# A change to a kernel

A Trainium2 kernel in raw Bass. Each change is traced through the code before it is run; then its result is given, and at the end why.

## The inputs

From the reference program:

~~~python
D_MODEL = 1024
BATCH = 1
SEQ = 512
DEPTH = 2
POOL_GROUPS = 4
POOL_GROUP_DIM = 64
POOL_WINDOWS = (2, 4, 8, 16)
D_POOL = POOL_GROUPS * POOL_GROUP_DIM
D_CONV = 256
CONV_WIDTH = 31
N_HEADS = 8
N_KV_HEADS = 2
HEAD_DIM = 64
D_ATTN = N_HEADS * HEAD_DIM
D_KV = N_KV_HEADS * HEAD_DIM
IDX_HEADS = 8
IDX_DIM = 64
TOPK_MAX = 256
Q_BLOCK = 128
ROPE_THETA = 10000.0
N_BRANCH = 3
IN_SIZES = (D_POOL, 2 * D_CONV, D_ATTN, D_KV, D_KV, IDX_HEADS * IDX_DIM, IDX_DIM, IDX_HEADS, N_BRANCH * D_MODEL)
D_IN = sum(IN_SIZES)
D_FF = 2816
FFN_CONV_WIDTH = 3
LN_EPS = 1e-5
DEEPNORM_ALPHA = (2 * DEPTH) ** 0.25
DEEPNORM_BETA = (8 * DEPTH) ** -0.25
GRID_W = 64
CTX_LEN = 256
N_EVEN = (DEPTH + 1) // 2
N_ODD = DEPTH // 2
EPS = 1e-6
RWKV_HEAD = 64
RWKV_HEADS = (3 * D_MODEL // 4) // RWKV_HEAD
RWKV_W = RWKV_HEADS * RWKV_HEAD
LORA_W = 64
LORA_A = 64
FOUR_GROUPS = 4
FOUR_W = D_MODEL - RWKV_W
FOUR_GROUP_W = FOUR_W // FOUR_GROUPS
MIX_W = RWKV_W + FOUR_W
RWKV_GN_EPS = 64e-5
def setup_inputs(seed=0):
    out = dict(first_inputs(seed))
    for name, value in second_inputs(seed + 1).items():
        if name != "x":
            out[name + "_2"] = value
    return out
def setup_inputs(seed=0):
    import zlib
    import numpy as np
    out = dict(_drawn_inputs(seed))
    spreads = {}
    factors = {'b_in': 4.073,
     'conv_dw_b': 5.036,
     'conv_ln_g': 8.0,
     'conv_ln_b': 8.0,
     'ffn_dw_b': 4.527,
     'ev_w2_2': 5.599,
     'ev_lnx_b_2': 4.477}
    for name, (base, spread) in spreads.items():
        noise = np.random.default_rng([zlib.crc32(name.encode()), seed]).standard_normal(out[name].shape)
        drawn = base * np.exp(spread * noise) if base else spread * noise
        out[name] = __import__('jax').numpy.asarray(drawn.astype(out[name].dtype))
    for name, factor in factors.items():
        out[name] = (out[name] * factor).astype(out[name].dtype)
    return out
~~~

## The kernel

This version passes the check below. Parts that the changes do not touch are left out, as marked.

~~~python
import math
from contextlib import ExitStack, contextmanager
import numpy as np
import concourse.bass as bass
from concourse import mybir
F32 = mybir.dt.float32
F32R = mybir.dt.float32r
I32 = mybir.dt.int32
ALU = mybir.AluOpType
ACT = mybir.ActivationFunctionType
AX_X = mybir.AxisListType.X
P = 128
# ... lines 13 to 17 left out
POOL_TAIL = max(POOL_WINDOWS)
# ... lines 19 to 27 left out
CTX = 256
T2 = CTX + L
GRID_W = 64
RW_HEADS = 12
RW_PAIRS = RW_HEADS // 2
RWKV_W = RW_HEADS * 64
# ... lines 34 to 39 stand in the diff
PICKED = -3.0e38
FUTURE = -2.0e38
MASKED = -1.0e30
ROUND = 12582912.0
TWO_PI_1 = 6.28125
TWO_PI_2 = float(np.float32(np.round((2 * math.pi - TWO_PI_1) * 2**22) / 2**22))
TWO_PI_3 = 2 * math.pi - TWO_PI_1 - TWO_PI_2
PI_IN = 3.1415925
def const_table():
    eye = np.eye(P)
# ... lines 50 to 76 left out
        for half in range(2):
# ... lines 78 to 86 left out
    t["lane"] = cls
    t["pick_pair"] = np.zeros((P, 2 * RW_HEADS - 2))
    t["pick_pair"][:64, RW_HEADS - 2] = t["pick_pair"][64:, RW_HEADS - 1] = 1.0 / 64
    t["pick_head"] = np.zeros((P, 2 * RET_HEADS - 1))
    t["pick_head"][:, RET_HEADS - 1] = 1.0 / P
    s, q = p[:, None] % 64, np.arange(64)[None, :]
# ... lines 93 to 102 stand in the diff
    t["dft_ch"] = np.concatenate([bd(np.cos(ang)), bd(np.sin(ang))], 1) / 8.0
    rc = np.stack([np.arange(L) // GRID_W, np.arange(L) % GRID_W], -1).astype(np.float32)
    inv = (np.float32(10000.0) ** (-np.arange(0, 64, 2, dtype=np.float32) / np.float32(64)))
    axial = (rc[:, :, None] * inv).reshape(L, 64)
    axial = np.concatenate([axial, axial], 1).T
    t["axial_cos"], t["axial_sin"] = np.cos(axial), np.sin(axial)
    widths, at = {}, 0
    for name, a in t.items():
        widths[name] = (at, a.shape[1])
        at += a.shape[1]
    return np.concatenate([a for a in t.values()], 1).astype(np.float32), widths
# ... lines 114 to 134 left out
CONSTS, CONST_AT = const_table()
class Used:
    sems, held, turn = [], None, 0
# ... lines 138 to 144 left out
    sems = []
# ... lines 146 to 157 left out
    Used.sems, Used.held = sems, ctx
# ... lines 159 to 164 left out
    Used.sems, Used.held = [], None
class Chain:
    def __init__(self, engine, sem):
        self.engine, self.sem, self.count = engine, sem, 0
# ... lines 169 to 172 left out
def cols(ap, at, n=1):
# ... lines 174 to 180 left out
    for view, row, at in vectors:
# ... lines 182 to 188 left out
def load_columns(nc, rows, columns, psum, ident, vectors):
# ... lines 190 to 192 left out
    def transfer(engine, start):
        engine.wait_ge(rows_zeroed, 1)
        for view, tile, r, at in pieces[start::2]:
            k, width = view.shape
            engine.dma_start(rows[r:r + k, tile, at:at + width], view).then_inc(rows_landed, 16)
# ... lines 198 to 217 left out
def layer_norm(nc, x, sq, stats, psum, mean_w, gain, bias, eps, silu=False, parts=None):
    K, T = x.shape[1], x.shape[2]
    mean, var = psum[:, 0:T], psum[:, 512:512 + T]
    with stage(nc, "mean_ready centered squared var_ready var_safe std_ready rstd_ready scaled result_ready rounded") as (block, sems):
# ... lines 222 to 249 left out
        def _(act):
# ... lines 251 to 255 left out
            for c in range(K):
# ... lines 257 to 259 left out
                if parts and c:
                    act.wait_ge(result_ready, c)
                    nc.scalar.activation(parts[0][:, c - 1, :], x[:, c - 1, :], ACT.Identity).then_inc(rounded, 1)
            if parts:
                act.wait_ge(result_ready, K)
                nc.scalar.activation(parts[0][:, K - 1, :], x[:, K - 1, :], ACT.Identity).then_inc(rounded, 1)
# ... lines 266 to 300 left out
class NormEnd:
    NAMES = "norm_scaled norm_shifted norm_rounded rest_dve rest_pool "
    COUNT = 5
# ... lines 304 to 306 left out
    def act(self, act):
        S, x = self.nc.scalar, self.x
        for c in range(KD + 1):
# ... lines 310 to 313 left out
            if c:
                act.wait_ge(self.shifted, c)
                S.activation(self.parts[0][:, c - 1, :], x[:, c - 1, :], ACT.Identity).then_inc(self.rounded, 1)
# ... lines 317 to 330 left out
class Ring:
    def __init__(self, nc, ctx, name, landing, width, split=2):
        sb = lambda what, n, dt: ctx.enter_context(nc.sbuf_tensor(f"{name}_{what}", [P, n, width], dt))
        self.landing, self.split = landing, split
        self.raw = sb("raw", landing, F32)[:, :, :]
        self.hi, self.lo = [], []
        if split:
            hi, lo = sb("hi", split, F32R), sb("lo", split, F32R)
            self.hi = [hi[:, i, :] for i in range(split)]
            self.lo = [lo[:, i, :] for i in range(split)]
class Ahead:
# ... lines 342 to 346 left out
        self.sems = [self.held.enter_context(nc.semaphore(f"ahead{Ahead.turn}_landed{i}")) for i in range(ring.landing)]
# ... lines 348 to 350 left out
    def width(self, i):
# ... lines 352 to 355 left out
    def lo(self, i):
# ... lines 357 to 359 left out
class Products:
    def __init__(self, nc, sems, ring, loads, groups, psum, regions, raw_tiles=(), both=(), ahead=None, pieces=1, need=None):
# ... lines 362 to 366 left out
        self.psum, self.regions, self.need = psum, regions, need
# ... lines 368 to 371 left out
        self.width = [sum(math.prod(view.shape[1:]) for _, view in parts) for parts in loads]
# ... lines 373 to 376 left out
        self.first = min(ring.split, len(self.split_tiles))
        self.sent, self.made = (n, ahead.split) if ahead else (0, 0)
# ... lines 379 to 385 left out
    def region(self, g):
        at, width = self.regions[self.region_at[g] % len(self.regions)]
# ... lines 388 to 407 left out
    def split_hi(self, act, i):
# ... lines 409 to 414 left out
        width, pieces = self.width[t], self.pieces if i == 0 else 1
# ... lines 416 to 428 left out
    def wait_lo(self, engine, i):
# ... lines 430 to 433 left out
        else:
            engine.wait_ge(self.lo_done, i - self.first + 1)
    def make_lo(self, engine, ops, i, done):
        t, pieces = self.split_tiles[i], self.pieces if i == 0 else 1
        n, width = self.ring.split, self.width[t]
# ... lines 439 to 449 left out
    def multiply(self, pe, g):
# ... lines 451 to 463 left out
        if tile in self.split_at:
            i = self.split_at[tile] % self.ring.split
            hi, lo = self.ring.hi[i], self.ring.lo[i]
# ... lines 467 to 473 left out
def block_of(at, k, n, left=0, width=None):
# ... lines 475 to 478 left out
def ffn(nc, ring, loads, groups, n_up, thirds, psum, u, cv, hidden, h, col, ahead, norm_of):
    with stage(nc, Products.names(ring, ahead) + NormEnd.NAMES + "step convolved activated multiplied rounded parted", ahead) as (block, sems):
# ... lines 481 to 502 left out
        def _(act):
# ... lines 504 to 506 left out
            def round_(i):
                act.wait_ge(multiplied, i + 1)
                nc.scalar.activation(hidden[0][:, i, :], cv[:, 2 * i % 4, :], ACT.Identity).then_inc(rounded, 1)
            norm.act(act)
            for g in range(n_up):
# ... lines 512 to 517 left out
                nc.scalar.activation(u[:, g % 2, 2:], s.region(g), ACT.Identity).then_inc(s.by_act, 1)
# ... lines 519 to 560 left out
def between(nc, pool_in, pool_w, pw, pool_y, conv, o, sq, stats, psum, mean_w, col, parts, ahead):
# ... lines 562 to 565 left out
    V, S = nc.vector, nc.scalar
    rest = lambda c, x: V.tensor_tensor(parts[1][:, c, :], x, parts[0][:, c, :].bitcast(F32), ALU.subtract)
    with stage(nc, names) as (block, sems):
# ... lines 569 to 571 left out
        def _(sp):
            for half in range(2):
                sp.dma_start(pool_w[64 * half:64 * half + 64, :, :],
                             pw.rearrange("(c h) i j -> h i c j", c=2)[half]).then_inc(pool_w_landed, 16)
# ... lines 576 to 578 left out
        def _(pe):
# ... lines 580 to 583 left out
            for c in range(2):
                for half in range(2):
                    ps = slice(64 * half, 64 * half + 64)
# ... lines 587 to 593 left out
        def _(act):
            for c in range(2):
                S.activation(parts[0][:, 4 + c, :], o[:, c, :], ACT.Identity).then_inc(o_rounded, 1)
# ... lines 597 to 599 left out
            for c in range(2, 4):
                S.activation(parts[0][:, 4 + c, :], o[:, c, :], ACT.Identity).then_inc(o_rounded, 1)
            act.wait_ge(var_safe, 1)
            S.activation(stats, stats, ACT.Sqrt).then_inc(std_ready, 1)
            for c in range(2):
                act.wait_ge(pool_scaled, c + 1)
                S.activation(parts[0][:, c, :], pool_y[:, c, :], ACT.Identity).then_inc(pool_rounded, 1)
# ... lines 607 to 610 left out
            for c in range(2):
                act.wait_ge(silu_done, c + 1)
                S.activation(parts[0][:, 2 + c, :], conv[:, c, :], ACT.Identity).then_inc(conv_rounded, 1)
# ... lines 614 to 639 left out
def merge_and_out(nc, ring, loads, groups, n_merge, psum, gates, early, y3, merged, wo_parts, h, ahead, next_tiles):
    with stage(nc, Products.names(ring, ahead) + "step opened merged rounded rested", ahead) as (block, sems):
# ... lines 642 to 660 left out
        def _(act):
# ... lines 662 to 664 left out
            def round_(m):
                act.wait_ge(merged_, m + 1)
                nc.scalar.activation(wo_parts[0](m), merged[:, m, :], ACT.Identity).then_inc(rounded, 1)
# ... lines 668 to 703 left out
def attention(nc, q, kd, qi, ki, v, wi, o, psum, common, ring, loads, groups, evacuate):
    ident = common["ident"]
    with ExitStack() as ctx:
        sb = lambda name, shape: ctx.enter_context(nc.sbuf_tensor(name, shape, F32))
# ... lines 708 to 722 left out
        with stage(nc, Products.names(ring) + names) as (block, sems):
# ... lines 724 to 726 left out
            bank = lambda b, n=512: psum[:, b * 512:b * 512 + n]
# ... lines 728 to 734 left out
            def _(pe):
                def logits(b, h, idx):
                    ps = slice(64 * (h % 2), 64 * (h % 2) + 64)
# ... lines 738 to 741 left out
                    nc.tensor.matmul(bank(idx % 2, (b + 1) * P), qi[ps, h // 2, b * P:(b + 1) * P],
                                     ki[ps, 0:(b + 1) * P], start=True, stop=True).then_inc(logits_ready, 1)
                def scores(b, h):
                    n = b * HEADS + h
                    ps = slice(64 * (h % 2), 64 * (h % 2) + 64)
# ... lines 747 to 750 left out
                    nc.tensor.matmul(bank(n % 2, (b + 1) * P), q[ps, h // 2, b * P:(b + 1) * P],
                                     kd[ps, h // 4, 0:(b + 1) * P], start=True, stop=True).then_inc(scores_ready, 1)
# ... lines 753 to 835 left out
            def _(dve):
# ... lines 837 to 839 left out
                for b in range(QB):
                    S = (b + 1) * P
                    if b:
                        for h in range(HEADS):
                            dve.wait_ge(logits_taken, idx + 1)
                            if h == 0:
                                made = nc.vector.tensor_scalar(score[:, 0:S], relu[:, idx % 2, 0:S], wi[:, b, 0:1], None, ALU.mult)
                            else:
                                made = nc.vector.scalar_tensor_tensor(score[:, 0:S], relu[:, idx % 2, 0:S], wi[:, b, h:h + 1],
# ... lines 849 to 859 left out
                        chain.then(nc.vector.tensor_copy(left_out[:, 0:P], common["masked"]))
# ... lines 861 to 880 left out
                    for n in range(2):
                        done = 2 * b + n
                        dve.wait_ge(pv_ready, done + 1)
                        nc.vector.tensor_copy(o[:, 2 * n:2 * n + 2, b * P:S],
                                              bank(6 + done % 2, 2 * P).rearrange("p (c n) -> p c n", c=2)).then_inc(o_taken, 1)
def product_stage(nc, ring, loads, groups, psum, regions, evacuate, also_pe=None, also_dve=None,
                  also_act=None, more="", raw_tiles=(), both=()):
# ... lines 888 to 919 left out
def dense(nc, offset, n_k, moving, step=256, columns=None, start=True, stop=True):
    def product(k, i, which, part):
        def issue(raw, hi, lo, region):
            at = offset + k * step
            to = region[:, columns[0]:columns[1]] if columns else region
# ... lines 925 to 930 left out
def split_chunks(nc, chunks, parts):
    with stage(nc, "rounded") as (block, sems):
        (rounded,) = sems
        @block.scalar
        def _(act):
            for c, x in enumerate(chunks):
                nc.scalar.activation(parts[0][:, c, :], x, ACT.Identity).then_inc(rounded, 1)
# ... lines 938 to 942 left out
def transpose_in(nc, x_tokens, h, psum, ident, x_dram):
    with stage(nc, "x_landed turned taken") as (block, sems):
# ... lines 945 to 960 left out
        def _(dve):
            width = x_tokens.shape[1] * P
# ... lines 963 to 966 left out
def rope_tables(nc, pos_i, rope, rope_dram, tmp, positions, inv_freq):
    with stage(nc, "positions_landed step reduced cos_arg made stored") as (block, sems):
        positions_landed, step, reduced, cos_arg, made, stored = sems
# ... lines 970 to 972 left out
        def _(sp):
            sp.dma_start(pos_i[:, :], positions.partition_broadcast(P)).then_inc(positions_landed, 16)
            sp.wait_ge(made, 2)
# ... lines 976 to 992 left out
        def _(act):
            act.wait_ge(reduced, 1)
            nc.scalar.activation(sin, a, ACT.Sin).then_inc(made, 1)
            act.wait_ge(cos_arg, 1)
            nc.scalar.activation(cos, q, ACT.Sin).then_inc(made, 1)
def first_block_layer(nc, l, w, h, parts, common, psum, rope_dram, columns):
# ... lines 999 to 1001 left out
    vectors, at = [], {}
# ... lines 1003 to 1005 left out
        at[name] = row
# ... lines 1007 to 1012 left out
        at[name] = row
        for half in range(2):
# ... lines 1015 to 1031 left out
    with ExitStack() as ctx:
        sb = lambda name, shape: ctx.enter_context(nc.sbuf_tensor(name, shape, F32))
# ... lines 1034 to 1042 left out
        with ExitStack() as inner:
# ... lines 1044 to 1065 left out
            def by_token(start, n, bias_at, kind):
                loads.append([(block_of(0, KD, n), w_in[:, :, start:start + n])])
                made = []
# ... lines 1069 to 1118 left out
            with stage(nc, names) as (block, sems):
                s = Products(nc, sems, ring, loads, groups, psum, [(512 * b, 512) for b in range(6)], (v_tile, wi_tile), pieces=4)
                rows_zeroed, rows_landed, bias_landed, rope_landed, ones_ready, columns_turned, columns_ready, turned, roped_out, step = s.more
                def transfer(engine, start):
                    engine.wait_ge(rows_zeroed, 1)
                    for view, tile, r, to in pieces[start::2]:
                        k, width = view.shape
                        engine.dma_start(rows[r:r + k, tile, to:to + width], view).then_inc(rows_landed, 16)
# ... lines 1127 to 1164 left out
                def _(dve):
# ... lines 1166 to 1202 left out
                    for i in range(2):
                        dve.wait_ge(s.by_act, s.evacuated(done_at[("pool", i)], "act"))
                        a, b = sums[:, 0, :], sums[:, 1, :]
                        for half in range(2):
                            ps = slice(64 * half, 64 * half + 64)
# ... lines 1208 to 1216 left out
                            other = sums[ps, which, 0:POOL_TAIL]
# ... lines 1218 to 1276 left out
LEVELS = (2, 4, 8, 16, 32)
# ... lines 1278 to 1280 left out
def modulation(nc, ctx, psum, fold, columns, at, mod, silu_c, w):
# ... lines 1282 to 1314 left out
    def also_dve(dve, s):
        turned, taken = s.more
        for i in range(tiles):
# ... lines 1318 to 1320 left out
            first = per_tile * (i % 6)
# ... lines 1322 to 1325 left out
def rms_norm(nc, pieces, sq, stats, psum, mean_d):
    with stage(nc, "squared sum_ready safe root scaled rstd_ready") as (block, sems):
# ... lines 1328 to 1333 left out
        lo, hi = spans[0][0], 1024
        @block.scalar
        def _(act):
            for (x, y, gain, bias, add_to), (a, b) in zip(pieces, spans):
                for c in range(KD):
                    nc.scalar.activation(sq[:, c, a - lo:b - lo], x[:, c, :], ACT.Square).then_inc(squared, 1)
            act.wait_ge(safe, 1)
            nc.scalar.activation(stats[:, 0:hi - lo], stats[:, 0:hi - lo], ACT.Sqrt).then_inc(root, 1)
# ... lines 1342 to 1357 left out
        def _(dve):
            dve.wait_ge(sum_ready, 1)
            nc.vector.tensor_scalar(stats[:, 0:hi - lo], psum[:, lo:hi], EPS2, None, ALU.add).then_inc(safe, 1)
            dve.wait_ge(root, 1)
            nc.vector.reciprocal(stats[:, 0:hi - lo], stats[:, 0:hi - lo]).then_inc(rstd_ready, 1)
            dve.wait_ge(rstd_ready, 1)
            i = 0
            for (x, y, gain, bias, add_to), (a, b) in zip(pieces, spans):
                for c in range(KD):
                    i += 1
                    nc.vector.tensor_tensor(y[:, c, :], x[:, c, :], stats[:, a - lo:b - lo], ALU.mult).then_inc(scaled, 1)
# ... lines 1369 to 1390 left out
def even_layer(nc, w, h, xc, common, psum, columns, at, mod, coef):
# ... lines 1392 to 1395 left out
    with ExitStack() as ctx:
        sb = lambda name, shape: ctx.enter_context(nc.sbuf_tensor("second_" + name, shape, F32))
        u = sb("mixed_in", [P, 20, T2])
        with ExitStack() as inner:
            sbi = lambda name, shape: inner.enter_context(nc.sbuf_tensor("second_" + name, shape, F32))
            gated = sbi("gated", [P, 10, T2])
            with ExitStack() as inner2:
# ... lines 1403 to 1408 left out
                mus = inner2.enter_context(nc.sbuf_tensor("mus", [P, 7, 20], F32))
# ... lines 1410 to 1422 left out
                with stage(nc, names) as (block, sems):
# ... lines 1424 to 1446 left out
                    def _(dve):
                        chain = Chain(dve, step_)
                        s.split_first(dve)
                        for g in range(20):
# ... lines 1451 to 1458 left out
                            for i, (dst, src, j) in enumerate(pairs):
                                made = nc.vector.scalar_tensor_tensor(dst, src, mus[:, j, g:g + 1], dst, ALU.mult, ALU.add)
                                if i < 5:
                                    chain.then(made)
                                else:
                                    made.then_inc(shifted, 1)
# ... lines 1465 to 1477 left out
def fourier(nc, gated, psum, w):
    with ExitStack() as ctx:
        sb = lambda name, shape: ctx.enter_context(nc.sbuf_tensor("second_" + name, shape, F32))
# ... lines 1481 to 1484 left out
        with stage(nc, "tables_landed by_channel taken by_token") as (block, sems):
# ... lines 1486 to 1512 left out
            def _(act):
                for i in range(12):
                    act.wait_ge(by_channel, i + 1)
                    nc.scalar.activation(z[:, i // 6, i % 6, :], psum[:, (i % 2) * 512:(i % 2) * 512 + 2 * P], ACT.Identity).then_inc(taken, 1)
            @block.vector
            def _(dve):
                for j in range(2):
                    dve.wait_ge(by_token, j + 1)
                    nc.vector.tensor_tensor(gated[:, 6 + j, :], wide(psum, 1 + j), gated[:, 8 + j, :], ALU.mult)
def halves_matmul(nc, out, lhsT, rhs, start=True, stop=True):
    for hf in range(2):
# ... lines 1524 to 1529 stand in the diff
class Recurrence:
    NAMES = "nv_ready nv_taken wau_ready wau_taken mr_ready mr_taken s_ready state_ready out_ready o_added "
    COUNT = 10
    ITEMS = ("nv", 0), ("nv", 1), ("wau", 0), ("nv", 2), ("wau", 1), ("mr", 0), ("step", 0), ("wau", 2), ("step", 1), \
            ("mr", 1), ("step", 2), ("step", 3), ("mr", 2), *(("step", k) for k in range(4, 12))
    MADE = tuple(item for item in ITEMS if item[0] != "step")
    def __init__(self, nc, sems, i, buf, psum, eye, alone=False):
        self.nc, self.i, self.d, self.buf, self.eye, self.alone = nc, i, i % 2, buf, eye, alone
# ... lines 1538 to 1546 left out
        what, k = self.ITEMS[item]
        return (4, 6)[k % 2] if what == "step" else self.MADE.index((what, k)) % 4
    def made(self, item, n):
        return self.columns(item, 4 * n).rearrange("p (c n) -> p c n", n=n)
    def s(self, k):
        return self.columns(self.ITEMS.index(("step", k)), CH)
    def slots(self, g):
        first = slot_of(self.i, self.starts[g])
        return slice(first, first + 4)
    def wait_bank(self, pe, item):
# ... lines 1557 to 1573 left out
    def pe(self, pe, item):
        what, g = self.ITEMS[item]
        b, nc = self.buf, self.nc
        if what != "step":
            self.wait_bank(pe, item)
            s0 = self.slots(g).start
        if what == "nv":
            for c in range(4):
                last = halves_matmul(nc, self.made(item, CH)[:, c, :], b.ntrk[:, s0 + c, 0:CH], b.v_tok[:, self.i // 2 % 2, self.starts[g] + c, :])
            last.then_inc(self.nv_ready, 1)
# ... lines 1584 to 1590 stand in the diff
            for c in range(4):
                last = halves_matmul(nc, self.made(item, 2 * CH)[:, c, :], b.wau[:, g, c, 0:CH], b.mats[:, s0 + c, CH:3 * CH])
            last.then_inc(self.mr_ready, 1)
        else:
            k, g = g, g // 4
            n = self.order[k]
            slot, c = slot_of(self.i, n), n - self.starts[g]
            if not self.alone or k == 0:
                self.wait_bank(pe, item)
# ... lines 1600 to 1603 left out
            else:
# ... lines 1605 to 1607 left out
                halves_matmul(nc, self.s(k), b.mr[:, g, c, CH:], b.st[:, k % 2, :], start=False, stop=True).then_inc(self.s_ready, 1)
# ... lines 1609 to 1621 left out
    def act(self, act, item):
        what, g = self.ITEMS[item]
        b, S = self.buf, self.nc.scalar
        if what == "nv":
            act.wait_ge(self.nv_ready, g + 1)
            S.activation(b.ax[:, self.slots(g), CH:], self.made(item, CH), ACT.Identity).then_inc(self.nv_taken, 1)
        elif what == "wau":
            act.wait_ge(self.wau_ready, g + 1)
            S.activation(b.wau[:, g, :, :], self.made(item, 2 * CH), ACT.Identity).then_inc(self.wau_taken, 1)
    def dve(self, dve, item):
        what, g = self.ITEMS[item]
        b, V = self.buf, self.nc.vector
        if what == "mr":
            made = self.made(item, 2 * CH)
            r = b.ar[:, self.i % 3, self.starts[g]:self.starts[g] + 4, CH:]
            dve.wait_ge(self.mr_ready, g + 1)
            V.tensor_tensor(b.mr[:, g, :, CH:], made[:, :, CH:], self.eye.unsqueeze(1).to_broadcast([P, 4, CH]), ALU.add).then_inc(self.mr_taken, 1)
            V.tensor_tensor(b.mr[:, g, :, 0:CH], made[:, :, 0:CH], r, ALU.add).then_inc(self.mr_taken, 1)
        elif what == "step":
# ... lines 1641 to 1643 left out
            if k % 4 == 3:
                g = k // 4
                o = b.o[:, self.i // 2 % 2, self.starts[g] * CH:(self.starts[g] + 4) * CH]
                dve.wait_ge(self.out_ready, g + 1)
                V.tensor_tensor(o, o, self.y, ALU.add).then_inc(self.o_added, 1)
    def due(self, place, places):
# ... lines 1650 to 1656 stand in the diff
        self.v_tok = sb("v_tok", 2, NCH, CH)
        self.wau, self.mr = sb("wau", GROUPS, 4, 2 * CH), sb("mr", GROUPS, 4, 2 * CH)
        self.st = sb("st", 2, CH)
        self.o, self.decay = sb("o", 2, T2), sb("decay", 3, NCH)
SLOTS = 2 * NCH
GROUPS = NCH // 4
def slot_of(i, j):
    return (NCH * i + j) % SLOTS
# ... lines 1665 to 1667 left out
def rwkv(nc, w, u_dram, o_dram, xc, common, psum, col, at, columns):
    passes = 2 * RW_PAIRS
    with ExitStack() as ctx:
        sb = lambda name, *shape: ctx.enter_context(nc.sbuf_tensor("second_" + name, [P, *shape], F32))
        m0, m1 = CONST_AT["upper"][0], CONST_AT["dft_ch"][0]
        masks = sb("masks", m1 - m0)
        mask = lambda name: masks[:, CONST_AT[name][0] - m0:sum(CONST_AT[name]) - m0]
        w2, lora = sb("w2", 2, RWKV_W), sb("lora", 2, T2)
        rkv = sb("rkv", 3, T2)
# ... lines 1677 to 1683 stand in the diff
        r, k0, v = rkv[:, 0, :], rkv[:, 1, :], rkv[:, 2, :]
        triple = lambda p: u_dram[:, 0:18, :].rearrange("p (s c) t -> p s c t", s=3)[:, :, p, :]
        eye = mask("eye64")
        with stage(nc, "landed tanh_ready reset_ones") as (block, sems):
            landed, tanh_ready, reset_ones = sems
# ... lines 1689 to 1710 left out
        class Terms:
            NAMES = ("w_projected a_projected sg_ready a_ready kk_ready squared norm_ready clamped root_ready sums_ready "
                     "rising exps_ready k_ready bonus_in bonus_ready step rkv_landed stored ")
            COUNT = 18
            PHASES = 12
            def __init__(self, sems, i, stores=None):
# ... lines 1717 to 1724 left out
                ar, bk = buf.ar[:, i % 3, :, :], buf.bk[:, i % 2, :, :]
# ... lines 1726 to 1728 left out
            def load(self, sp):
                if self.loads:
                    sp.dma_start(rkv[:, :, :], triple(self.p)).then_inc(self.rkv_landed, 16)
                if self.stores is not None:
                    sp.dma_start(o_dram[:, self.stores, :], buf.o[:, self.stores % 2, :]).then_inc(self.stored, 16)
# ... lines 1734 to 1836 left out
        def first_terms():
            with stage(nc, Terms.NAMES) as (block, sems):
                terms = Terms(sems, 0)
# ... lines 1840 to 1848 left out
                def _(pool):
                    for phase in range(terms.phases):
                        terms.pool(pool, phase)
                @block.vector
                def _(dve):
                    chain = Chain(dve, terms.step)
                    for phase in range(terms.phases):
                        terms.dve(dve, phase, chain)
        def products(i):
# ... lines 1858 to 1871 stand in the diff
            last_level = len(LEVELS) - 1
            UNIT_PLACES = 6
# ... lines 1874 to 1886 stand in the diff
                @block.tensor
                def _(pe):
                    def beside(place):
                        for phase in terms.due(place, PLACES):
                            terms.pe(pe, phase)
                        for item in rec.due(place, PLACES):
                            rec.pe(pe, item)
# ... lines 1894 to 1899 stand in the diff
                            if what == "v":
                                last = halves_matmul(nc, to[:, c, :], v[:, x * CH:(x + 1) * CH], eye)
                            elif what == "tok":
                                halves_matmul(nc, to[:, c, 0:CH], bk[:, x, a_], eye)
                                last = halves_matmul(nc, to[:, c, CH:], bk[:, x, r_], eye)
                            elif what == "a":
                                last = halves_matmul(nc, to[:, c, :], ar[:, x, a_], eye)
                            elif what == "kr":
                                last = halves_matmul(nc, to[:, c, :], bk[:, x, r_], ar[:, x, :])
# ... lines 1909 to 1946 stand in the diff
                    def beside(place):
                        for phase in terms.due(place, PLACES):
                            terms.act(act, phase)
                        for item in rec.due(place, PLACES):
                            rec.act(act, item)
                    for n, (g, what) in enumerate(units):
                        if by[n] == "act":
                            act.wait_ge(unit_ready, n + 1)
                            if what == "v":
                                dst = buf.v_tok[:, p % 2, starts[g]:starts[g] + 4, :]
                            elif what == "tok":
                                dst = buf.mats[:, slots(g), 2 * CH:]
# ... lines 1959 to 1964 stand in the diff
                        if n < len(rounds):
                            level, g = rounds[n]
                            act.wait_ge(y_ready, n + 1)
                            S.activation(y[:, own(g), :], bank_y(n), ACT.Identity).then_inc(y_taken, 1)
                        beside(UNIT_PLACES + n)
                @block.vector
                def _(dve):
                    chain = Chain(dve, terms.step)
                    def beside(place):
                        for phase in terms.due(place, PLACES):
                            terms.dve(dve, phase, chain)
                        for item in rec.due(place, PLACES):
                            rec.dve(dve, item)
# ... lines 1978 to 1985 stand in the diff
                            made.then_inc(taken_dve, 1)
                        for place in after_unit(n):
                            beside(place)
                    for n in range(len(rounds) + 1):
                        beside(UNIT_PLACES + n)
# ... lines 1991 to 2022 stand in the diff
        for i in range(passes):
            products(i)
        with stage(nc, "stored " + Recurrence.NAMES) as (block, sems):
            rec = Recurrence(nc, sems[1:], passes - 1, buf, psum, eye, alone=True)
            @block.tensor
            def _(pe):
                for item in range(rec.items):
                    rec.pe(pe, item)
# ... lines 2031 to 2039 left out
            def _(sp):
                sp.wait_ge(rec.o_added, GROUPS)
                sp.dma_start(o_dram[:, RW_PAIRS - 1, :], buf.o[:, (RW_PAIRS - 1) % 2, :]).then_inc(sems[0], 16)
# ... lines 2043 to 2045 left out
        sb = lambda name, shape: ctx.enter_context(nc.sbuf_tensor("second_" + name, shape, F32))
# ... lines 2047 to 2117 left out
def over_tokens(nc, offset, parts, split, step=256):
    made = []
# ... lines 2120 to 2132 left out
def odd_layer(nc, w, h, xc, common, psum, coef, lg):
    with ExitStack() as ctx:
        sb = lambda name, shape: ctx.enter_context(nc.sbuf_tensor("second_" + name, shape, F32))
# ... lines 2136 to 2206 left out
        with ExitStack() as inner:
# ... lines 2208 to 2219 left out
            with stage(nc, names) as (block, sems):
                (dist_landed, exponent, near_ready, far_ready, far_b_ready, decay_ready, scores_ready, weighted_ready,
                 o_ready, squared, mean_ready, safe, root, inverted, spread, taken, step, y_ready, rows_landed) = sems
# ... lines 2223 to 2232 left out
                def _(pe):
# ... lines 2234 to 2244 left out
                    for hd in range(RET_HEADS):
                        for c in range(6):
                            if hd + 1 < RET_HEADS:
                                score(hd + 1, c)
                            if c == 0 and hd >= 2:
                                pe.wait_ge(y_ready, hd - 1)
# ... lines 2251 to 2285 left out
                def _(dve):
# ... lines 2287 to 2313 left out
                    def gate(hd):
                        dve.wait_ge(squared, hd + 1)
                        nc.vector.tensor_tensor(y[:, hd, :], result(hd), g_[:, hd, :], ALU.mult).then_inc(y_ready, 1)
# ... lines 2317 to 2333 left out
                    dve.wait_ge(y_ready, RET_HEADS)
# ... lines 2335 to 2340 left out
def second_block(nc, w, out, h, common, psum, columns):
    with ExitStack() as ctx:
        sb = lambda name, shape: ctx.enter_context(nc.sbuf_tensor("second_" + name, shape, F32))
# ... lines 2344 to 2349 left out
        vectors, at = [], {}
# ... lines 2351 to 2363 left out
        with ExitStack() as inner:
            x_tokens = inner.enter_context(nc.sbuf_tensor("ctx_tokens", [P, 2, D], F32))
# ... lines 2366 to 2374 left out
        V, S = nc.vector, nc.scalar
# ... lines 2376 to 2426 left out
        sb = lambda name, shape, dt=F32: ctx.enter_context(nc.sbuf_tensor(name, shape, dt))
        psum = ctx.enter_context(nc.psum_tensor("psum", [P, 8 * 512], F32))
# ... lines 2429 to 2463 left out
    arrays.update(consts=CONSTS, dft_ctx=dft_ctx, dft_seq=dft_seq, retention=retention_tables(), head_rows=head_rows())
# ... lines 2465 to 2470 left out
~~~

## The check

Each version is built for the chip and then run in the instruction-level simulator with its race detector on. The run must end, and the outputs must be finite and agree with the reference within bounds. A version can fail by a data race, a semaphore race, a deadlock, NaN or inf, wrong values, a read of memory that it has not written, or a refusal by the build. The simulator fills memory that was never written with NaN and refuses most reads of bytes that still belong to an earlier tile.

## Change 1, to the kernel above

~~~diff
--- before.py
+++ after.py
@@ -34,6 +34,7 @@
 N_SHIFT = 3 * RWKV_W + 256
 CH = 64
 NCH = T2 // CH
+HB = CH // 2
 RET_HEADS = 8
 DECAY = math.exp(-0.5)
 C_POOL, C_CONV, C_Q, C_K, C_V, C_QI, C_KI, C_WI, C_GATE = 0, 256, 768, 1280, 1408, 1536, 2048, 2112, 2120
@@ -93,10 +94,14 @@
     t["upper"] = np.concatenate([s < q, s <= q], 1)
     t["lower"] = np.concatenate([s > q, s >= q], 1)
     t["eye64"] = s == q
-    for b in (1, 2, 4, 8, 16, 32):
+    s, q = p[:, None] % 32, np.arange(32)[None, :]
+    t["eye32"] = np.concatenate([s == q, s == q], 1)
+    for b in (1, 2, 4, 8, 16):
         off = (s // (2 * b) == q // (2 * b)) * (s // b != q // b)
-        t[f"up{b}"] = off * (s < q)
-        t[f"lo{b}"] = off * (s > q)
+        up, lo = off * (s < q), off * (s > q)
+        t[f"up{b}"] = np.concatenate([up, lo], 1) if b == 1 else up
+        t[f"lo{b}"] = np.concatenate([lo, up], 1) if b == 1 else lo
+    t["block"] = (p[:, None] // 32 % 2 == np.arange(2)[None, :]).astype(float)
     k64 = np.arange(64)
     ang = 2 * np.pi * np.outer(k64, k64) / 64
     bd = lambda m: np.kron(np.eye(2), m)
@@ -1524,6 +1529,16 @@
         ps = slice(64 * hf, 64 * hf + 64)
         last = nc.tensor.matmul(out[ps, :], lhsT[ps, :], rhs[ps, :], start=start, stop=stop)
     return last
+def quarters_matmul(nc, out, lhsT, rhs):
+    for j in range(4):
+        ps = slice(HB * j, HB * j + HB)
+        last = nc.tensor.matmul(out[ps, :], lhsT[ps, :], rhs[ps, :], start=True, stop=True)
+    return last
+def halves_of_chunks(nc, out, lhsT, rhs):
+    for j in range(4):
+        hf, at = slice(64 * (j // 2), 64 * (j // 2) + 64), slice(HB * (j % 2), HB * (j % 2) + HB)
+        last = nc.tensor.matmul(out[HB * j:HB * j + HB, :], lhsT[hf, at], rhs[hf, at], start=True, stop=True)
+    return last
 def group_starts(d):
     order = chunk_order(d)
     return [min(order[4 * g:4 * g + 4]) for g in range(GROUPS)]
@@ -1584,7 +1599,7 @@
         elif what == "wau":
             pe.wait_ge(self.nv_taken, g + 1)
             for c in range(4):
-                last = halves_matmul(nc, self.made(item, 2 * CH)[:, c, :], b.wb[:, s0 + c, 0:CH], b.ax[:, s0 + c, :])
+                last = halves_matmul(nc, self.made(item, 2 * CH)[:, c, :], b.wb[:, s0 + c, :], b.ax[:, s0 + c, :])
             last.then_inc(self.wau_ready, 1)
         elif what == "mr":
             pe.wait_ge(self.wau_taken, g + 1)
@@ -1650,7 +1665,7 @@
         return range(self.items * place // places, self.items * (place + 1) // places)
 class Operands:
     def __init__(self, sb):
-        self.ntrk, self.wb = sb("ntrk", SLOTS, 2 * CH), sb("wb", SLOTS, 2 * CH)
+        self.ntrk, self.wb = sb("ntrk", SLOTS, 2 * CH), sb("wb", SLOTS, CH)
         self.mats = sb("mats", SLOTS, 4 * CH)
         self.ax = sb("ax", SLOTS, 2 * CH)
         self.ar, self.bk = sb("ar", 3, NCH, 2 * CH), sb("bk", 2, NCH, 2 * CH)
@@ -1677,7 +1692,7 @@
         reset, sg, cum, a, kk, e1, e2, e3, tmp = (sb(n, T2) for n in "reset sg cum a kk e1 e2 e3 tmp".split())
         k = sg
         buf = Operands(sb)
-        y, off = sb("y", NCH, CH), sb("off", 2, 4, CH)
+        y, off, mt, wc = sb("y", NCH, HB), sb("off", 2, 4, HB), sb("mt", NCH, HB), sb("wc", NCH, CH)
         omka = sb("omka", RW_PAIRS)
         V, S, PE, G = nc.vector, nc.scalar, nc.tensor, nc.gpsimd
         by_chunk = lambda x: x.rearrange("p (n t) -> p n t", t=CH)
@@ -1858,14 +1873,17 @@
             p, d = divmod(i, 2)
             ar, bk, starts = buf.ar[:, i % 3, :, :], buf.bk[:, i % 2, :, :], group_starts(d)
             pair_mask = "upper" if d == 0 else "lower"
-            pre_t, pre_f = ("up", "lo") if d == 0 else ("lo", "up")
+            pre_t = "up" if d == 0 else "lo"
+            first, other = (0, 1) if d == 0 else (1, 0)
+            half = lambda hf, j: slice(64 * hf + HB * j, 64 * hf + HB * j + HB)
+            columns_of = lambda j: slice(HB * j, HB * j + HB)
             over = lambda name: mask(name).unsqueeze(1).to_broadcast([P, 4, mask(name).shape[1]])
             bank = lambda b, n: psum[:, b * 512:b * 512 + 4 * n].rearrange("p (c n) -> p c n", n=n)
-            kinds = (["v"] if d == 0 else []) + ["tok", "kr", "br", "a", "m"]
+            kinds = (["v"] if d == 0 else []) + ["tok", "kr", "br", "a", "blocks"]
             units = [(g, what) for g in range(GROUPS) for what in kinds]
             by = ["act" if what in ("v", "tok", "a") else "dve" for _, what in units]
             taken_by = lambda n, who: by[:n + 1].count(who)
-            width = {"v": CH, "tok": 2 * CH, "kr": 2 * CH, "br": 2 * CH, "a": CH, "m": CH}
+            width = {"v": CH, "tok": 2 * CH, "kr": 2 * CH, "br": 2 * CH, "a": CH, "blocks": CH}
             slots = lambda g: slice(slot_of(i, starts[g]), slot_of(i, starts[g]) + 4)
             own = lambda g: slice(4 * g, 4 * g + 4)
             rounds = [(level, g) for level in range(len(LEVELS)) for g in range(GROUPS)]
@@ -1874,13 +1892,13 @@
             PLACES = UNIT_PLACES + len(rounds) + 1
             after_unit = lambda n: range(UNIT_PLACES * n // len(units), UNIT_PLACES * (n + 1) // len(units))
             BANKS = 4
-            bank_y, bank_w = lambda n: bank(n % 2, CH), lambda n: bank(2 + n % 2, 2 * CH)
-            names = "unit_ready taken_act taken_dve wt_scaled wt_begun wf_begun masked y_ready y_taken w_ready w_added "
+            bank_y, bank_w = lambda n: bank(n % 2, HB), lambda n: bank(2 + n % 2, CH)
+            names = "unit_ready taken_act taken_dve blocks_copied w_begun widened masked y_ready y_taken w_ready w_added last_copied "
             with stage(nc, names + Terms.NAMES + Recurrence.NAMES) as (block, sems):
-                (unit_ready, taken_act, taken_dve, wt_scaled, wt_begun, wf_begun, masked, y_ready, y_taken, w_ready,
-                 w_added) = sems[:11]
-                terms = Terms(sems[11:11 + Terms.COUNT], i + 1, p - 1 if d == 1 and p else None)
-                rec = Recurrence(nc, sems[11 + Terms.COUNT:], i - 1, buf, psum, eye)
+                (unit_ready, taken_act, taken_dve, blocks_copied, w_begun, widened, masked, y_ready, y_taken, w_ready,
+                 w_added, last_copied) = sems[:12]
+                terms = Terms(sems[12:12 + Terms.COUNT], i + 1, p - 1 if d == 1 and p else None)
+                rec = Recurrence(nc, sems[12 + Terms.COUNT:], i - 1, buf, psum, eye)
                 @block.sync
                 def _(sp):
                     terms.load(sp)
@@ -1894,6 +1912,8 @@
                     for n, (g, what) in enumerate(units):
                         if n >= BANKS:
                             pe.wait_ge(taken_act if by[n - BANKS] == "act" else taken_dve, taken_by(n - BANKS, by[n - BANKS]))
+                            if units[n - BANKS][1] == "blocks":
+                                pe.wait_ge(blocks_copied, units[n - BANKS][0] + 1)
                         to = bank(n % BANKS, width[what])
                         for c in range(4):
                             x, a_, r_ = starts[g] + c, slice(0, CH), slice(CH, 2 * CH)
@@ -1909,38 +1929,49 @@
                             elif what == "br":
                                 last = halves_matmul(nc, to[:, c, :], bk[:, x, a_], ar[:, x, :])
                             else:
-                                last = halves_matmul(nc, to[:, c, :], ar[:, x, a_], bk[:, x, a_])
+                                halves_of_chunks(nc, to[:, c, 0:HB], bk[:, x, a_], ar[:, x, a_])
+                                last = halves_of_chunks(nc, to[:, c, HB:], ar[:, x, a_], bk[:, x, a_])
                         last.then_inc(unit_ready, 1)
                         for place in after_unit(n):
                             beside(place)
                     pe.wait_ge(taken_act, by.count("act"))
                     pe.wait_ge(taken_dve, by.count("dve"))
+                    pe.wait_ge(blocks_copied, GROUPS)
                     for n in range(len(rounds) + 1):
                         if n < len(rounds):
                             level, g = rounds[n]
-                            pe.wait_ge(masked, n + 1)
+                            if level < last_level:
+                                pe.wait_ge(masked, n + 1)
                             if level == 0:
-                                pe.wait_ge(wf_begun, g + 1)
-                                pe.wait_ge(wt_begun, g + 1)
+                                pe.wait_ge(w_begun, g + 1)
                             else:
                                 pe.wait_ge(w_added, n - 2)
                             if n >= 2:
                                 pe.wait_ge(y_taken, n - 1)
                             for c in range(4):
-                                last = halves_matmul(nc, bank_y(n)[:, c, :], off[:, n % 2, c, :], buf.wb[:, slots(g).start + c, CH:])
+                                x = own(g).start + c
+                                if level < last_level:
+                                    last = quarters_matmul(nc, bank_y(n)[:, c, :], off[:, n % 2, c, :], wc[:, x, HB:])
+                                else:
+                                    for hf in range(2):
+                                        last = PE.matmul(bank_y(n)[half(hf, other), c, :], buf.mats[half(hf, first), slots(g).start + c, columns_of(other)],
+                                                         wc[half(hf, first), x, HB:], start=True, stop=True)
                             last.then_inc(y_ready, 1)
                         beside(UNIT_PLACES + n)
                         if n:
                             level, g = rounds[n - 1]
-                            s0 = slots(g).start
                             pe.wait_ge(y_taken, n)
                             if n > 2:
                                 pe.wait_ge(w_added, n - 2)
                             for c in range(4):
-                                wt, y_ = buf.wb[:, s0 + c, 0:CH], y[:, own(g).start + c, :]
-                                last = halves_matmul(nc, bank_w(n)[:, c, 0:CH], y_, wt)
+                                wt, y_ = wc[:, own(g).start + c, 0:HB], y[:, own(g).start + c, :]
                                 if level < last_level:
-                                    last = halves_matmul(nc, bank_w(n)[:, c, CH:], wt, y_)
+                                    quarters_matmul(nc, bank_w(n)[:, c, 0:HB], y_, wt)
+                                    last = quarters_matmul(nc, bank_w(n)[:, c, HB:], wt, y_)
+                                else:
+                                    for hf in range(2):
+                                        last = PE.matmul(bank_w(n)[half(hf, first), c, 0:HB], y_[half(hf, other), :], wt[half(hf, other), :],
+                                                         start=True, stop=True)
                             last.then_inc(w_ready, 1)
                 @block.scalar
                 def _(act):
@@ -1959,6 +1990,9 @@
                             else:
                                 dst = buf.ax[:, slots(g), 0:CH]
                             S.activation(dst, bank(n % BANKS, width[what]), ACT.Identity).then_inc(taken_act, 1)
+                        elif what == "blocks":
+                            act.wait_ge(unit_ready, n + 1)
+                            S.activation(mt[:, own(g), :], bank(n % BANKS, CH)[:, :, 0:HB], ACT.Identity).then_inc(blocks_copied, 1)
                         for place in after_unit(n):
                             beside(place)
                     for n in range(len(rounds) + 1):
@@ -1978,8 +2012,8 @@
                     for n, (g, what) in enumerate(units):
                         if by[n] == "dve":
                             dve.wait_ge(unit_ready, n + 1)
-                            if what == "m":
-                                made = V.tensor_tensor(buf.wb[:, slots(g), CH:], bank(n % BANKS, CH), over(pre_f + "1"), ALU.mult)
+                            if what == "blocks":
+                                made = V.tensor_tensor(wc[:, own(g), :], bank(n % BANKS, CH), over(pre_t + "1"), ALU.mult)
                             else:
                                 dst = buf.ntrk[:, slots(g), :] if what == "kr" else buf.mats[:, slots(g), 0:2 * CH]
                                 made = V.tensor_tensor(dst, bank(n % BANKS, 2 * CH), over(pair_mask), ALU.mult)
@@ -1991,32 +2025,41 @@
                         if n:
                             level, g = rounds[n - 1]
                             dve.wait_ge(w_ready, n)
-                            n_cols = 2 * CH if level < last_level else CH
-                            w_ = buf.wb[:, slots(g), 0:n_cols]
-                            V.tensor_tensor(w_, w_, bank_w(n)[:, :, 0:n_cols], ALU.add).then_inc(w_added, 1)
+                            if level < last_level:
+                                w_ = wc[:, own(g), :]
+                                V.tensor_tensor(w_, w_, bank_w(n), ALU.add).then_inc(w_added, 1)
+                            else:
+                                dve.wait_ge(widened, 2 * g + 2)
+                                for hf in range(2):
+                                    V.tensor_copy(buf.wb[half(hf, first), slots(g), columns_of(other)], bank_w(n)[half(hf, first), :, 0:HB])\
+                                        .then_inc(last_copied, 1)
                 @block.gpsimd
                 def _(pool):
                     def off_diagonal(n):
                         level, g = rounds[n]
                         if n >= 2:
                             pool.wait_ge(y_ready, n - 1)
-                        G.tensor_tensor(off[:, n % 2, :, :], buf.mats[:, slots(g), 0:CH], over(f"{pre_t}{LEVELS[level]}"), ALU.mult)\
+                        G.tensor_tensor(off[:, n % 2, :, :], mt[:, own(g), :], over(f"{pre_t}{LEVELS[level]}"), ALU.mult)\
                             .then_inc(masked, 1)
+                    def widen(g):
+                        pool.wait_ge(w_added, GROUPS * (last_level - 1) + g + 1)
+                        for j in range(2):
+                            G.tensor_scalar(buf.wb[:, slots(g), columns_of(j)], wc[:, own(g), 0:HB], mask("block")[:, j:j + 1], None, ALU.mult)\
+                                .then_inc(widened, 1)
                     for g in range(GROUPS):
-                        pool.wait_ge(taken_dve, taken_by(len(kinds) * (g + 1) - 3, "dve"))
-                        G.tensor_tensor(buf.wb[:, slots(g), 0:CH], buf.mats[:, slots(g), 0:CH], over(pre_t + "1"), ALU.mult).then_inc(wt_scaled, 1)
-                        pool.wait_ge(wt_scaled, g + 1)
-                        G.tensor_tensor(buf.wb[:, slots(g), 0:CH], buf.wb[:, slots(g), 0:CH], over("eye64"), ALU.add).then_inc(wt_begun, 1)
                         pool.wait_ge(taken_dve, taken_by(len(kinds) * (g + 1) - 1, "dve"))
-                        G.tensor_tensor(buf.wb[:, slots(g), CH:], buf.wb[:, slots(g), CH:], over("eye64"), ALU.add).then_inc(wf_begun, 1)
+                        G.tensor_tensor(wc[:, own(g), :], wc[:, own(g), :], over("eye32"), ALU.add).then_inc(w_begun, 1)
                         if g < 2:
+                            pool.wait_ge(blocks_copied, g + 1)
                             off_diagonal(g)
                     for place in range(UNIT_PLACES):
                         for phase in terms.due(place, PLACES):
                             terms.pool(pool, phase)
                     for n in range(len(rounds) + 1):
-                        if 2 <= n < len(rounds):
+                        if 2 <= n < GROUPS * last_level:
                             off_diagonal(n)
+                        elif GROUPS * last_level <= n < len(rounds):
+                            widen(rounds[n][1])
                         for phase in terms.due(UNIT_PLACES + n, PLACES):
                             terms.pool(pool, phase)
         first_terms()
~~~

### Trace

1. The hunks, in diff order.
   - Constants: `HB = 32`. `eye32` is added, the level masks shrink to 32 columns (64 for `up1`/`lo1`), the 32-level masks go, and `block` [P,2] is added.
   - Helpers: `quarters_matmul` and `halves_of_chunks` are added.
   - `Recurrence` "wau": it reads `b.wb[:, s0 + c, :]`, and `wb` shrinks to [SLOTS, 64].
   - Buffers: `y`, `off`, `mt` are 32 wide; `wc` is [NCH, 64].
   - Units: "m" becomes "blocks". Banks 0-1 carry `bank_y`, banks 2-3 `bank_w`.
   - Semaphores: `blocks_copied`, `w_begun`, `widened` and `last_copied` are new. `sems[:11]` becomes `sems[:12]`.
   - PE: unit products, quarter rounds, and a special last level.
   - ACT: copies a "blocks" bank to `mt`.
   - DVE: writes `wc`, adds while below the last level, and copies to `wb` at the last level.
   - Pool: adds `eye32`, runs `off_diagonal` below the last level, then `widen`.

2. Sizes. `T2 = CTX + L` with CTX 256 and SEQ 512 gives 768, so NCH = 12 and GROUPS = 3. `ITEMS` agrees: steps 0 to 11 and g from 0 to 2. `LEVELS` has five entries, `last_level` = 4, and there are 15 rounds, 0 to 14. The last level is rounds 12, 13 and 14. The PE loop runs n = 0 to 15.

3. Are the masks built and sliced correctly? `masks` spans "upper" to "dft_ch", and every new name is inserted between them. The widths are 128+128+64+64+128+8·32+2 = 770, against 1088 before. `eye32` is 64 wide and matches `wc[:, own(g), :]`; `up2` to `up16` are 32 wide and match `off`. `block` is 1 where the partition's 32-block parity equals j. `over(pre_t + "1")` for d=1 is `[lo, up]`, matching wc = [transposed form | plain form]. Sound.

4. Semaphore unpacking. The `names` prefix has twelve words: unit_ready, taken_act, taken_dve, blocks_copied, w_begun, widened, masked, y_ready, y_taken, w_ready, w_added, last_copied. The offsets are 12. They agree.

5. Are the quarter products legal and right? Row and column starts are 0, 32, 64 and 96, which the Trainium skill's TensorE page allows as tile positions. `halves_of_chunks` for j=1 takes rows 0-63 and columns 32-63 of both operands, into partitions 32-63: the second diagonal block. Each quadrant of a bank is fed from one row tile within a unit, and no group accumulates, so `start=True` clearing written-bits costs nothing.

6. Last-level algebra, d=0: first=0, other=1. y at partitions 32-63 is Mt01ᵀ·Wf00. The next product, y_ᵀ·wt on partitions 32-63, writes Wt00·Mt01·Wt11 to partitions 0-31. DVE copies that to `wb` rows 0-31, columns 32-63. That is the missing block. For d=1 the indices swap and the lower block results. ACT copies all four quadrants of `bank_y`; the quadrants not rewritten hold values from rounds 10 and 11, written and finite, and are not used afterwards. Closed.

7. `widen`: Pool waits `w_added` ≥ 3·3+g+1 = 10, 11, 12 for g = 0, 1, 2. Those are the adds of rounds 9, 10, 11, the last for each group. DVE waits `widened` ≥ 2g+2 before overwriting the off block: 2, 4, 6. Pool reaches `widen` at n = 12, 13, 14, once each. Values agree. The two `widen` writes touch separate column halves.

8. "blocks" readers. ACT runs `pe`-gated `act.wait_ge(unit_ready, n + 1)` and reads `bank(n % BANKS, CH)[:, :, 0:HB]`. DVE waits on the same value and reads all of that bank. PE reuse of the bank waits for both `taken_dve` and `blocks_copied`, so write-after-read is closed. But does anything order the two readers against each other? No printed wait does. The Trainium skill's PSUM page counts ScalarE-read with VectorE-read on one bank and quadrant as a collision. This depends on the two reads overlapping in time, and it moves no bytes in a conventional race. It stays as a possible fault.

9. Pool start: `taken_by(len(kinds) * (g + 1) - 1, "dve")` includes the "blocks" unit, so `wc` is written before `eye32` is added. `off_diagonal(g)` for g<2 follows `blocks_copied` ≥ g+1. Round 2 runs later without its own `blocks_copied` wait, but it waits `y_ready` ≥ 1, and PE issues round 0 only after `pe.wait_ge(blocks_copied, GROUPS)`. Closed.

10. Counting `masked`: 12 increments, rounds 0 to 11. The PE wait on n+1 is guarded by `level < last_level`, so its maximum is 12. Closed.

11. Counting `w_added`. Its only increment is DVE's `V.tensor_tensor(w_, w_, bank_w(n), ALU.add).then_inc(w_added, 1)`, now inside `if level < last_level`. DVE performs it for n-1 = 0 to 11: twelve increments. The last-level branch increments `last_copied` instead, twice per round. The ACT and Pool lines never increment `w_added`.

12. PE waits on it. First branch, level above 0: `pe.wait_ge(w_added, n - 2)`. At n=3 it asks 1; at n=12, 10; at n=14, 12. All are reachable. Second branch, left as it was: `if n > 2:` then `pe.wait_ge(w_added, n - 2)`. At n=4 it asks 2; at n=13, 11; at n=14, 12, met by round 11's add. At n=15, handling round 14, it asks 13.

13. Can 13 be reached? Rounds 12, 13 and 14 add nothing to `w_added`, so it ends at 12. PE stops before round 14's products, `w_ready` stays at 14, and DVE at n=15 waits for `w_ready` ≥ 15. Neither can advance. This happens in the first `products(0)` stage, on every schedule and independent of data.

14. Weighing. The algebra, the masks and `widen` hold. The double read of a "blocks" bank in step 8 comes earlier in time but is only possible, depending on overlap and on whether a read pair is reported. The wait for 13 against a total of 12 is certain, so a hang is the forecast, with a bank conflict as the lesser alternative.

Verdict before the run: it deadlocks (chance of passing: 2 in 100).

### Result

The version failed with a data race.

~~~text
PsumBankConflict: PSUM bank conflict (core 0): Activation READ(psum) and the earlier DVE READ(psum) both use PSUM bank 1, partitions 0-31, and nothing orders them: the earlier instruction is DVE instruction #1708 and engine Activation is only synchronized with DVE instructions through #1705.
Prior Instruction I-12373 : DVE TensorTensor wait:S[unit_ready_0]>=6 out=[dt.float32@second_wc_set:[[768, 128], [1, 256]]] in=[dt.float32@psum_set+512:[[4096, 128], [1, 256]], dt.float32@second_masks_set+384:[[770, 128], [0, 4], [1, 64]]] op=AluOpType.mult  update:S[taken_dve_0]++1
Current Instruction I-12308 : ACT Activation wait:S[unit_ready_0]>=6 out=[dt.float32@second_mt_set:[[384, 128], [1, 128]]] in=[dt.float32@psum_set+512:[[4096, 128], [64, 4], [1, 32]], 0, 1, 0] func=ActivationFunctionType.Identity  update:S[blocks_copied_0]++1
~~~

## Trying a fix

Step 8: both readers of unit 5's bank 1 wait only `unit_ready` ≥ 6; Activation is synchronized with DVE through #1705, not #1708. ACT must wait for that unit's `taken_dve`. Step 13's unreachable `w_added` 13 must become round 12's two `last_copied` increments.

~~~diff
--- before.py
+++ after.py
@@ -1962,5 +1962,7 @@
                             level, g = rounds[n - 1]
                             pe.wait_ge(y_taken, n)
-                            if n > 2:
+                            if n - 2 > GROUPS * last_level:
+                                pe.wait_ge(last_copied, 2 * (n - 2 - GROUPS * last_level))
+                            elif n > 2:
                                 pe.wait_ge(w_added, n - 2)
                             for c in range(4):
@@ -1992,5 +1994,5 @@
                             S.activation(dst, bank(n % BANKS, width[what]), ACT.Identity).then_inc(taken_act, 1)
                         elif what == "blocks":
-                            act.wait_ge(unit_ready, n + 1)
+                            act.wait_ge(taken_dve, taken_by(n, "dve"))
                             S.activation(mt[:, own(g), :], bank(n % BANKS, CH)[:, :, 0:HB], ACT.Identity).then_inc(blocks_copied, 1)
                         for place in after_unit(n):
~~~

`taken_by(n, "dve")` counts the "blocks" read itself, so ACT starts after it; DVE reaches that unit without needing ACT's copy. At n=15 PE asks `last_copied` ≥ 2, which DVE supplies at n=13 after `widened` ≥ 2, freeing bank 3. Earlier `w_added` waits stop at 12. The main risk is a fault in the rounds that the first run never reached; a pass is likelier than not. Chance of passing: 82 in 100.

The patched version passed the check.

The run passed with both hunks in place; the patched version was not run on a chip. The patch cures the fault: ACT's copy now follows DVE's read of the same bank. It gives up the overlap of those two reads, and ACT's later work now also waits for that read by DVE. DVE could have waited on `blocks_copied` instead; that was not run. The statement that DVE reaches the unit without needing ACT's copy rests in part on lines of `Terms` and `Recurrence` that are left out; the pass bears it out. The `last_copied` hunk was not tested alone, and no run reported the hang that it removes; that rests on the count.

## Why change 1 failed

The deciding rule is in the Trainium skill's PSUM page: two engines on one bank and quadrant at the same time collide even when both only read. It measured ScalarE reads against VectorE reads raising `PSUM_COLLISION`, with mostly wrong data. On a chip the error and wrong data can follow when the reads overlap, which is possible here because one increment can release both. Before the change, each unit's bank had one reader, chosen by `by[n]`.

The trace in hindsight. Step 8 found the pair and cited the right rule, but filed it as "a possible fault" that depends on the reads overlapping in time. Step 14 then called it "only possible, depending on overlap and on whether a read pair is reported" and ranked the hang above it. The check fails on two engines' accesses to one PSUM bank and quadrant that nothing orders, whatever their timing, and this pair comes long before round 14. "It moves no bytes in a conventional race" was also beside the point: two reads that collide can return wrong data all the same.

The hang in steps 11 to 13 is sound by count, but the reported stop came first, so it was not run. The patched version does not have it: at n = 15 PE waits for `last_copied` ≥ 2·(13 − 12) = 2 in place of `w_added` ≥ 13. That orders round 14's products after round 12's two copies out of the same bank, 3.

To carry over. When a change puts accesses of two engines, reads included, on one PSUM bank and quadrant, look for a wait or a chain of waits that orders them; a shared wait on the producer does not. For the check, rank such an unordered pair by where it stands in the program, not by whether the accesses would overlap in time.
